# A change to a kernel

A Trainium2 kernel in raw Bass. Each change is traced through the code before it is run; then its result is given, and at the end why.

## The inputs

From the reference program:

~~~python
D_MODEL = 1024
BATCH = 1
SEQ = 512
DEPTH = 1
CTX_LEN = 256
GRID_W = 64
N_MIXERS = 3
ALPHA = (2 * DEPTH) ** 0.25
BETA = (8 * DEPTH) ** -0.25
LN_EPS = 1e-6
RMS_EPS = 1e-6
N_MOD = 6
FFN_HIDDEN = -(-8 * D_MODEL // (3 * 256)) * 256
POOL_WINDOWS = (2, 4, 8, 16)
N_POOL_GROUPS = len(POOL_WINDOWS)
POOL_GROUP_DIM = D_MODEL // N_POOL_GROUPS
HGRN_HEAD_DIM = 128
HGRN_HEADS = D_MODEL // HGRN_HEAD_DIM
HGRN_CHUNK = 64
NA_HEAD_DIM = 64
NA_HEADS = D_MODEL // NA_HEAD_DIM
NA_ROWS = 8
NA_COLS = 16
NA_QBLOCK = 16
NA_KBAND = 32
N_POOL_LAYERS = len(range(0, DEPTH, N_MIXERS))
N_HGRN_LAYERS = len(range(1, DEPTH, N_MIXERS))
N_NA_LAYERS = len(range(2, DEPTH, N_MIXERS))
DEPTH_2 = 2
N_MIXERS_2 = 2
N_MLA_LAYERS = (DEPTH_2 + 1) // N_MIXERS_2
N_HYENA_LAYERS = DEPTH_2 // N_MIXERS_2
MLA_HEADS = 8
QK_NOPE_DIM = 128
QK_ROPE_DIM = 64
V_HEAD_DIM = 128
Q_LORA_RANK = 384
KV_LORA_RANK = 256
MLA_IN_DIM = Q_LORA_RANK + KV_LORA_RANK + QK_ROPE_DIM
ROPE_THETA = 10000.0
def setup_inputs(seed=0):
    out = dict(first_inputs(seed))
    for name, value in second_inputs(seed + 1).items():
        if name != "x":
            out[name + "_2"] = value
    return out
def setup_inputs(seed=0):
    import zlib
    import numpy as np
    out = dict(_drawn_inputs(seed))
    spreads = {}
    factors = {'pool_scale': 8.0,
     'mla_g_q_2': 8.0,
     'mla_g_kv_2': 8.0,
     'hy_freq_2': 3.381,
     'ln2_g_2': 2.762,
     'hy_d_bias_2': 2.853,
     'ln2_b_2': 5.025}
    for name, (base, spread) in spreads.items():
        noise = np.random.default_rng([zlib.crc32(name.encode()), seed]).standard_normal(out[name].shape)
        drawn = base * np.exp(spread * noise) if base else spread * noise
        out[name] = __import__('jax').numpy.asarray(drawn.astype(out[name].dtype))
    for name, factor in factors.items():
        out[name] = (out[name] * factor).astype(out[name].dtype)
    return out
~~~

## The kernel

This version passes the check below. Parts that the changes do not touch are left out, as marked.

~~~python
import math
from contextlib import ExitStack
import numpy as np
import concourse.bass as bass
from concourse import mybir
F32 = mybir.dt.float32
F32R = mybir.dt.float32r
I32 = mybir.dt.int32
ACT = mybir.ActivationFunctionType
ALU = mybir.AluOpType
AX_X = mybir.AxisListType.X
P = 128
T = 512
D = 1024
KD = D // P
FF = 2816
KF = FF // P
# ... lines 18 to 20 left out
KQ, KKV = RQ // P, RKV // P
# ... lines 22 to 24 left out
ALPHA_1 = 2.0 ** 0.25
# ... lines 26 to 56 left out
class Signals:
    def __init__(self, new):
        self.w_landed = [new("w_landed_even"), new("w_landed_odd")]
        self.w_hi = new("w_hi")
        self.w_lo = new("w_lo")
        self.w_used = new("w_used")
# ... lines 63 to 78 left out
        self.mod_in = [new(f"mod_in{i}") for i in range(MOD_OWN + MOD_SHARED)]
        self.mod_used = new("mod_used")
        self.affine = new("affine")
        self.mlp = new("mlp")
        self.sin_arg = new("sin_arg")
        self.hid = new("hid")
        self.fsd_cleared = new("fsd_cleared")
# ... lines 86 to 93 stand in the diff
        self.pooled = new("pooled")
        self.diff = new("diff")
        self.diff_whole = new("diff_whole")
        self.diff_hi = new("diff_hi")
        self.diff_lo = new("diff_lo")
        self.x_scaled = new("x_scaled")
        self.pool_done = new("pool_done")
        self.x_ready = new("x_ready")
# ... lines 102 to 173 left out
        self.odd_part = new("odd_part")
        self.minus_part = new("minus_part")
        self.plus_part = new("plus_part")
# ... lines 177 to 189 left out
        self.nc, self.at = nc, at
# ... lines 191 to 194 left out
class Buffers:
    def __init__(self, nc, ctx):
        self.ps = ctx.enter_context(nc.psum_tensor("ps", [P, 8, 512], F32))
        low = -(-nc.sbuf_base // 64) * 64
        sb = Place(nc, low)
        self.X = sb("x_residual", [P, KD, T])
# ... lines 201 to 204 left out
        self.WH = sb("w_hi", [P, 2, CHUNK], F32R)
        self.WL = sb("w_lo", [P, 2, CHUNK], F32R)
        self.w_slots = [(self.WH[:, i, :], self.WL[:, i, :]) for i in range(2)]
        self.PV = sb("params", [P, N_PARAMS])
        self.MOD = sb("mod_x", [P, 48])
        self.AFF = sb("affine", [P, 7, 2, KD])
# ... lines 211 to 218 left out
        sb = Place(nc, norm_at)
# ... lines 220 to 223 left out
        sb = Place(nc, stage_at)
# ... lines 225 to 230 left out
        sb = Place(nc, stage_at + 14 * 4 * T)
        for e in range(2):
            self.w_slots.append(tuple(sb(f"w_{part}_extra{e}", [P, CHUNK], F32R)[:, :] for part in ("hi", "lo")))
        sb = Place(nc, norm_at)
        self.band = sb("pool_band", [P, 12, BAND])
        assert sb.at <= norm_at + 4 * 4 * T
        self.hx, self.hidn = self.val, self.x_sum
        sb = Place(nc, stage_at)
        self.MW = sb("mod_ring", [P, 3, D])
        self.c_row = sb("silu_c_row", [P, D])
        self.fw1 = sb("fw1", [HY_EMB, HY_W])
        self.fws = sb("fw23_bias_freq", [HY_W, 2 * HY_W + 4])
        self.fsd = sb("fw_out_sum_diff", [P, 2, 2, D])
# ... lines 244 to 250 stand in the diff
        assert sb.at <= nc.sbuf_usable_end
        self.mod_slots = ([self.MW[:, i, :] for i in range(3)] + [self.MW2[:, i, :] for i in range(MOD_OWN - 3)] +
                          [self.x_tok[:, i, :] for i in range(MOD_SHARED)])
        sb = Place(nc, odd_at)
        self.zt = sb("positions_features", [HY_EMB, T])
        self.red = sb("sin_turns", [HY_W, T])
        self.fwo = self.val[0:HY_W, :, :].rearrange("p (o d h) t -> p o d (h t)", o=2, d=2)
        self.tab = Place(nc, table_at)("dft_table", [P, 16, P])
        sb = Place(nc, norm_at)
        self.QH = sb("q_hi", [P, 6, T], F32R)
        self.QL = sb("q_lo", [P, 6, T], F32R)
        sb.at = max(sb.at, stage_at)
# ... lines 263 to 284 left out
        sb = Place(nc, heads_at)
# ... lines 286 to 288 left out
        sb = Place(nc, norm_at)
# ... lines 290 to 292 left out
        sb.at = max(sb.at, stage_at)
# ... lines 294 to 299 left out
        sb = Place(nc, y_at)
# ... lines 301 to 315 left out
        at, n = PARAMS[name]
# ... lines 317 to 319 left out
        at, n = PARAMS[name]
# ... lines 321 to 323 left out
    def norms(self):
        AFF, par_all = self.AFF, self.par_all
        return (
            (EPS_1, (AFF[:, 1, 0, :], AFF[:, 1, 1, :]), (AFF[:, 2, 0, :], AFF[:, 2, 1, :])),
            (EPS_1, (par_all("ln_g1"), par_all("ln_b1")), (ALPHA_2, AFF[:, 3, 1, :])),
            (EPS_2, (par_all("a_g0"), par_all("a_b0")), (ALPHA_2, AFF[:, 4, 1, :])),
            (EPS_2, (par_all("f_g0"), par_all("f_b0")), (ALPHA_2, AFF[:, 5, 1, :])),
            (EPS_2, (par_all("a_g1"), par_all("a_b1")), (ALPHA_2, AFF[:, 6, 1, :])),
            (EPS_2, None, (par_all("f_g1"), par_all("f_b1"))),
        )
MOD_ORDER = (1, 0, 2, 3, 4, 5)
MOD_LATE = 40
MOD_OWN, MOD_SHARED = 5, 4
MOD_READS = (16, 24, 40, 48)
# ... lines 338 to 351 stand in the diff
    return v // 4, v % 4 // 2, v % 2
def dft_block(kind, parity, k, f):
    return ((kind * 2 + parity) * 2 + k) * 2 + f
def weight_slots():
    slots, last, at = [], [0, 0], 0
    for c in range(N_CHUNKS):
        if c in EXTRA:
            slots.append((2 + EXTRA[c], c - 2 - EXTRA[c]))
        else:
            slots.append((at % 2, last[at % 2]))
            last[at % 2] = c + 1
            at += 1
    return slots
WEIGHT_SLOTS = weight_slots()
def down_tile(S, f, m):
    if m % 4 == 3:
        return S.w_used, FIRST_CHUNK[FFNS[f][1]] + (m + 1) * KF // 8
    return S.down_done, 6 * f + m + 1 - m // 4
# ... lines 370 to 383 stand in the diff
    def mark(self, instruction):
        instruction.then_inc(self.sem, 1)
        self.n += 1
        return self.n
def tensor_program(PE, B, S):
    ps, AH, AL = B.ps, B.AH, B.AL
    def mm3(o, lh, ll, rh, rl, start, stop, **kw):
        PE.matmul(o, lh, rh, start=start, stop=False, **kw)
        PE.matmul(o, lh, rl, start=False, stop=False, **kw)
        return PE.matmul(o, ll, rh, start=False, stop=stop, **kw)
    def chunk(c):
        PE.wait_ge(S.w_lo, c + 1)
        return [part.rearrange("p (b m) -> p b m", m=P) for part in B.weights(c)]
    def linear(c, bank, rh, rl):
# ... lines 398 to 400 left out
        ins.then_inc(S.w_used, 1)
    def three_with_norm(c, i):
        blocks = []
        for k in range(KD):
            PE.wait_ge(S.ln_lo, 8 * i + k + 1)
            for m in range(3):
                if k == 0:
                    blocks.append(chunk(c + m))
                wh, wl = blocks[m]
                ins = mm3(ps[:, m, :], wh[:, k, :], wl[:, k, :], AH[:, k, :], AL[:, k, :], k == 0, k == KD - 1)
                if k == KD - 1:
# ... lines 412 to 445 stand in the diff
                ins = PE.matmul(ps[:, POOL_BANKS[k], BAND_AT[s]:BAND_AT[s] + BAND], B.x_tok[:, s, k * P:(k + 1) * P],
# ... lines 447 to 461 stand in the diff
                a = 2 * (m // 2) + k
                PE.wait_ge(S.diff_lo, 4 * cc + a + 1)
                ins = mm3(ps[:, POOL_BANKS[tile], :], wh[:, 2 * m + k, :], wl[:, 2 * m + k, :], AH[:, a, :], AL[:, a, :],
                          k == 0, k == 1)
            if m == 3:
                ins.then_inc(S.w_used, 1)
            else:
                ins.then_inc(S.pool_done, 1)
    def first_norm_mean():
        PE.wait_ge(S.x_ready, 7)
        for k in range(KD):
            if k == KD - 1:
                PE.wait_ge(S.x_ready, KD)
            ins = PE.matmul(ps[:, 7, :], B.mean_w[:, :], B.X[:, k, :], start=(k == 0), stop=(k == KD - 1))
        ins.then_inc(S.ln_mean, 1)
    def start():
# ... lines 478 to 487 left out
        taps(0)
        PE.wait_ge(S.fw_sums, 2)
        taps(1)
        PE.wait_ge(S.dft_in, 16)
        unit(0)
        taps(2)
# ... lines 494 to 519 stand in the diff
            ins = PE.matmul(ps[:, 7, 4 * slot + q:4 * slot + q + 1], data[:, q * P:(q + 1) * P], B.mean_w[:, 0:1],
                            start=(start and q == 0), stop=False, skip_group_check=True)
        return ins
    def inverse_rows_of(i):
        PE.wait_ge(S.ln_power, i + 1)
        for q in range(4):
            ins = PE.matmul(ps[:, RSTD_BANKS[i], q * P:(q + 1) * P], B.stat[:, 1, q:q + 1].broadcast_to([P, P]),
                            B.ident[:, :], start=True, stop=True, skip_group_check=True)
# ... lines 528 to 531 left out
    def keep_busy(c, n):
        high, _ = B.weights(c)
        for _ in range(n):
            PE.matmul(ps[:, 2, :], high[:, 0:P], high[:, 0:T], start=True, stop=True)
    def norm(i):
        follows = AFTER_NORM[i]
        if follows is not None:
            c = FIRST_CHUNK[follows]
            chunk(c)
            PE.wait_ge(S.x_ready, 8 * i + 3)
# ... lines 542 to 552 left out
    def out_linear(name, i, rh, rl, first=0):
        for m in range(first, KD):
            wh, wl = chunk(FIRST_CHUNK[name] + m)
            if m in (4, 5):
                PE.wait_ge(S.x_ready, 8 * i + m - 3)
# ... lines 558 to 562 left out
            ins.then_inc(S.w_used, 1)
    def ffn(f, i):
# ... lines 565 to 585 left out
        after = i + 1
        for m in range(KD):
            if m >= 2:
                PE.wait_ge(S.x_ready, 8 * after + m - 1)
            for k in range(KF):
# ... lines 591 to 599 left out
                if block % 8 == 7:
                    ins.then_inc(S.w_used, 1)
                elif k == KF - 1:
                    ins.then_inc(S.down_done, 1)
    def attention():
        base = FIRST_CHUNK["mla_in"]
        def sum_squares(m):
            bank, first = (6, m == 0) if m < KQ else (7, m == KQ)
# ... lines 608 to 636 left out
        def queries(c, h):
            ins = projected(c + h // 2, h % 2, h)
            if h % 2:
                ins.then_inc(S.w_used, 1)
# ... lines 641 to 737 left out
    def hyena():
# ... lines 739 to 761 left out
        def forward(half, f):
# ... lines 763 to 766 left out
            elif half == 0 or f == 0:
                PE.wait_ge(S.minus_part, 2 * s)
                PE.wait_ge(S.plus_part, 2 * s)
# ... lines 770 to 779 left out
        def invert(half, f):
            s = 2 * half + f
            if f == 0:
                PE.wait_ge(S.minus_part, min(4 * half + 6, 16))
                PE.wait_ge(S.plus_part, min(4 * half + 6, 16))
# ... lines 785 to 787 left out
            high, low = product_slot(B, s)
# ... lines 789 to 842 left out
        for low in (0, 4):
            for m, (wh, wl) in enumerate(blocks):
# ... lines 845 to 848 left out
                if low:
                    ins.then_inc(S.w_used, 1)
# ... lines 851 to 870 left out
def scalar_program(SC, B, S):
    ps, X, AH = B.ps, B.X, B.AH
    def w_hi(c):
        if c >= N_CHUNKS:
            return
        if WEIGHT_SLOTS[c][1]:
            SC.wait_ge(S.w_used, WEIGHT_SLOTS[c][1])
        SC.wait_ge(S.w_landed[c % 2], 16 * (c // 2 + 1))
        SC.activation(B.weights(c)[0], B.WR[:, c % 2, :], ACT.Copy).then_inc(S.w_hi, 1)
    def start():
# ... lines 881 to 883 left out
        SC.dma_start(B.tab[:, :, :], B.a["dft_fwd"]).then_inc(S.dft_in, 16)
# ... lines 885 to 887 left out
        SC.activation(B.c_row[:, :], B.c_row[:, :], ACT.Silu).then_inc(S.silu_c, 1)
        SC.wait_ge(S.consts_made, 6)
        for layer in range(3):
            SC.wait_ge(S.sin_arg, layer + 1)
            SC.activation(B.hidn[0:HY_W, :], B.flt[0:HY_W, 0, 0, :], ACT.Sin).then_inc(S.hid, 1)
# ... lines 893 to 903 stand in the diff
                          bias=B.MOD[:, k:k + 1]).then_inc(S.diff_whole, 1)
        def diff_hi(k):
            SC.wait_ge(S.diff_whole, k + 1)
# ... lines 907 to 939 stand in the diff
        def first_hi(k):
# ... lines 941 to 967 stand in the diff
        if k < LEAD:
            SC.wait_ge(S.ln_centred, KD + LEAD * (i - 1) + k + 1)
        else:
            SC.wait_ge(S.x_ready, 8 * i + k + 1)
# ... lines 972 to 974 left out
    def norm(i):
# ... lines 976 to 980 left out
        if to_a is None:
            for k in range(KD):
                SC.wait_ge(S.ln_scaled, 8 * i + k + 1)
                SC.activation(X[:, k, :], B.val[:, k, :], ACT.Identity,
                              bias=keep[1][:, k:k + 1]).then_inc(S.ln_keep, 1)
            return
        for k in range(KD + 1):
            if k < KD:
                SC.wait_ge(S.ln_scaled, 8 * i + k + 1)
                SC.activation(AH[:, k, :], B.val[:, k, :], ACT.Identity,
                              bias=to_a[1][:, k:k + 1]).then_inc(S.ln_hi, 1)
            if k == 6:
                w_hi(FIRST_CHUNK[AFTER_NORM[i]] + 3)
            if k:
                SC.activation(X[:, k - 1, :], B.val[:, k - 1, :], ACT.Identity, scale=keep[0],
                              bias=keep[1][:, k - 1:k]).then_inc(S.ln_keep, 1)
    def ffn(f):
# ... lines 998 to 1000 left out
        def first(j):
            c, u = base + 2 * j, j % 2
            SC.wait_ge(S.w_used, c + 1)
# ... lines 1004 to 1007 left out
            else:
                if j >= 2:
                    SC.wait_ge(S.hidden, KF * f + j - 1)
                SC.activation(B.CA[:, u, :], ps[:, 2 * u, :], ACT.Copy,
                              scale=B.par(conv, 3 * j + 1)).then_inc(S.cv_mid, 1)
        def second(j):
# ... lines 1014 to 1016 left out
            SC.wait_ge(S.w_used, c + 1)
            SC.activation(B.CG[:, u, :], ps[:, 2 * u + 1, :], ACT.Copy,
                          scale=B.par(conv, 3 * KF + 3 * j + 1)).then_inc(S.cv_mid, 1)
# ... lines 1020 to 1024 left out
        if f == 0:
            for k in range(KD):
                SC.wait_ge(S.ln_scaled_x, k + 1)
                SC.activation(X[:, k, :], X[:, k, :], ACT.Identity,
                              bias=B.AFF[:, 2, 1, k:k + 1]).then_inc(S.ln_keep, 1)
# ... lines 1030 to 1058 left out
    def attention():
        base = FIRST_CHUNK["mla_in"]
        for m in range(6):
            if m in (0, 1, 5):
                w_hi(base + (4, 5, None, None, None, 6)[m])
            SC.wait_ge(S.w_used, base + m + 1)
            SC.activation(B.LAT[:, m, :], ps[:, m, :], ACT.Copy).then_inc(S.lat, 1)
# ... lines 1066 to 1075 left out
        def lat_hi(m):
            SC.wait_ge(S.lat_norm, m + 1)
            SC.activation(AH[:, m, :], B.LAT[:, m, :], ACT.Copy).then_inc(S.lat_hi, 1)
        def rotated_hi(n, dst, src):
            SC.wait_ge(S.rotated, n)
            SC.activation(dst, src, ACT.Copy).then_inc(S.rotated_hi, 1)
        def q_hi(c, h):
            SC.wait_ge(S.w_used, c + h // 2 + 1)
            SC.activation(B.QH[:, h, :], ps[:, h, :], ACT.Copy).then_inc(S.q_hi, 1)
# ... lines 1085 to 1146 left out
    def hyena():
        base = FIRST_CHUNK["hy_in"]
        def mid(m):
# ... lines 1150 to 1152 left out
            SC.activation(B.U[:, m, :], ps[:, branch_bank(m), :], ACT.Copy,
                          scale=B.par("hy_short", 3 * m + 1)).then_inc(S.branch_mid, 1)
# ... lines 1155 to 1161 left out
        def table_hi(t):
# ... lines 1163 to 1165 left out
            SC.activation((B.FH, B.IH)[t][:, :, :].rearrange("p a b -> p (a b)"), B.raw_tabs[:, 1 - t, :],
                          ACT.Copy).then_inc(S.tables_hi, 1)
        def z_hi(half, part):
            for q in (2 * part, 2 * part + 1):
# ... lines 1170 to 1177 left out
                SC.activation(B.ZS[half][0][:, q, :], ps[:, turn_bank(half, q), :], ACT.Copy).then_inc(S.z_hi, 1)
        def odd_parts(half, f):
            s = 2 * half + f
            SC.wait_ge(S.freq, s + 1)
            if s:
                SC.wait_ge(S.plus_part, 2 * s)
            SC.activation(B.OD[:, 0, :], ps[:, 3, :], ACT.Copy).then_inc(S.odd_part, 1)
            SC.activation(B.OD[:, 1, :], ps[:, 5, :], ACT.Copy).then_inc(S.odd_part, 1)
        def prod_hi(half, f):
            s = 2 * half + f
            high, _ = product_slot(B, s)
            for i, (part, dst) in enumerate(PRODUCT_SUMS):
# ... lines 1190 to 1194 left out
                SC.activation(high[:, part, :], X[:, dst, :], ACT.Copy).then_inc(S.prod_hi, 1)
        def out_hi(m):
            SC.wait_ge(S.gated, 8 + m + 1)
            if m == 0:
                SC.wait_ge(S.w_used, base + 24)
            SC.activation(AH[:, m, :], B.U[:, m, :], ACT.Copy).then_inc(S.out_hi, 1)
# ... lines 1201 to 1259 left out
def gpsimd_program(GP, B, S):
    own = Chain(S.pool_self)
    def w_lo(c):
        GP.wait_ge(S.w_hi, c + 1)
        high, low = B.weights(c)
        GP.tensor_tensor(low, B.WR[:, c % 2, :], f32(high),
                         ALU.subtract).then_inc(S.w_lo, 1)
    def half_lo(c, half):
        GP.wait_ge(S.w_hi, c + 1)
        high, low = B.weights(c)
        cols = slice(half * CHUNK // 2, (half + 1) * CHUNK // 2)
        return GP.tensor_tensor(low[:, cols], B.WR[:, c % 2, cols], f32(high[:, cols]), ALU.subtract)
    def w_los(name, skip=0):
        n = dict(STREAM)[name]
        for c in range(FIRST_CHUNK[name] + skip, FIRST_CHUNK[name] + n):
            w_lo(c)
    def power(row):
        return GP.tensor_tensor(B.stat[:, row + 1, :], B.stat[:, row, :], B.minus_half[:, :], ALU.pow)
    def start():
        GP.memset(B.fsd[:, :, :, :], 0.0).then_inc(S.fsd_cleared, 1)
        def pool_lo(cc):
            for a in range(4):
                k = 4 * cc + a
# ... lines 1283 to 1297 stand in the diff
        if late:
            own.mark(half_lo(FIRST_CHUNK[AFTER_NORM[i]] + 1, 0))
        GP.wait_ge(S.ln_stat, i + 1)
        power(0).then_inc(S.ln_power, 1)
        if late:
            half_lo(FIRST_CHUNK[AFTER_NORM[i]] + 1, 1).then_inc(S.w_lo, 1)
            w_lo(FIRST_CHUNK[AFTER_NORM[i]] + 2)
            w_lo(FIRST_CHUNK[AFTER_NORM[i]] + 3)
# ... lines 1306 to 1312 left out
    def attention():
        base = FIRST_CHUNK["mla_in"]
        w_lo(base + 4)
        GP.wait_ge(S.rms_var, 1)
# ... lines 1317 to 1319 left out
        GP.wait_ge(S.rms_var, 2)
# ... lines 1321 to 1324 left out
    def hyena():
        base = FIRST_CHUNK["hy_in"]
        def minus_cos(half, f):
            s = 2 * half + f
            GP.wait_ge(S.minus_part, 2 * s + 2)
            GP.wait_ge(S.filter_in, 16 * (s + 1))
            own.mark(GP.tensor_tensor(B.X[:, 6, :], B.X[:, 2, :], B.KS[:, 1, :], ALU.mult))
            t = own.mark(GP.tensor_tensor(B.X[:, 7, :], B.X[:, 3, :], B.KS[:, 3, :], ALU.mult))
            GP.wait_ge(S.pool_self, t)
            GP.tensor_tensor(B.X[:, 6, :], B.X[:, 6, :], B.X[:, 7, :], ALU.subtract).then_inc(S.v_cos, 1)
        def minus_sin():
            own.mark(GP.tensor_tensor(B.X[:, 2, :], B.X[:, 2, :], B.KS[:, 3, :], ALU.mult))
            t = own.mark(GP.tensor_tensor(B.X[:, 3, :], B.X[:, 3, :], B.KS[:, 1, :], ALU.mult))
            GP.wait_ge(S.pool_self, t)
            GP.tensor_tensor(B.X[:, 2, :], B.X[:, 2, :], B.X[:, 3, :], ALU.add).then_inc(S.v_sin, 1)
# ... lines 1340 to 1387 left out
def vector_program(VE, B, S):
    ps, X, AH, AL = B.ps, B.X, B.AH, B.AL
    own = Chain(S.dve_self)
# ... lines 1391 to 1399 left out
    AFF, par_all = B.AFF, B.par_all
    def mod_tile(t):
# ... lines 1402 to 1405 left out
        VE.tensor_tensor_reduce(out=src, in0=src, in1=B.c_row[:, :], scale=1.0, scalar=0.0, op0=ALU.mult,
                                op1=ALU.add, accum_out=B.MOD[:, m:m + 1]).then_inc(S.mod_used, 1)
    def mod_read(step):
        low, high = ((0,) + MOD_READS)[step], MOD_READS[step]
        VE.wait_ge(S.mod_used, high)
# ... lines 1411 to 1416 left out
        if step == 0:
            VE.tensor_scalar(AFF[:, 0, 0, :], B.mod(1), 1.0, None, ALU.add).then_inc(S.affine, 1)
# ... lines 1419 to 1432 left out
    def mod_tiles(low, high):
        for t in range(low, high):
            mod_tile(t)
            if t + 1 in MOD_READS:
                mod_read(MOD_READS.index(t + 1))
    def start():
# ... lines 1439 to 1446 left out
        for layer in range(3):
            VE.wait_ge(S.mlp, layer + 1)
            arg = B.flt[0:HY_W, 0, 0, :]
            at = 2 * HY_W
            after(own.mark(VE.tensor_scalar(arg, ps[0:HY_W, 0, :], B.fws[:, at + layer:at + layer + 1],
                                            B.fws[:, at + 3:at + 4], ALU.add, ALU.mult)))
            reduced(arg, B.red[:, :]).then_inc(S.sin_arg, 1)
            if layer == 0:
                kept_rows()
                VE.wait_ge(S.silu_c, 1)
                mod_tiles(0, 1)
            else:
                VE.wait_ge(S.fw_out_in, 16)
# ... lines 1460 to 1543 stand in the diff
        var, d2, sums = B.stat[:, 0, :], B.stat[:, 1, :], B.stat[:, 2:4, :].rearrange("p a b -> p (a b)")
        def shifted(k):
            return own.mark(VE.tensor_tensor(X[:, k, :], X[:, k, :], ps[:, 6, :], ALU.subtract))
        marks = {}
        early = 3
        if i:
            VE.wait_ge(S.ln_turned, i + 1)
            after(own.mark(VE.tensor_copy(sums, ps[:, 7, 0:8])))
            after(own.mark(VE.tensor_tensor(d2, B.stat[:, 3, :], B.stat[:, 3, :], ALU.mult)))
            VE.scalar_tensor_tensor(out=var, in0=B.stat[:, 2, :], scalar=eps, in1=d2, op0=ALU.add,
                                    op1=ALU.subtract).then_inc(S.ln_stat, 1)
# ... lines 1555 to 1558 left out
        gain, bias = to_a if to_a is not None else keep
# ... lines 1560 to 1562 left out
        def low(k):
            VE.wait_ge(S.ln_hi, 8 * i + k + 1)
            VE.scalar_tensor_tensor(out=AL[:, k, :], in0=B.val[:, k, :], scalar=bias[:, k:k + 1],
                                    in1=f32(AH[:, k, :]), op0=ALU.add, op1=ALU.subtract).then_inc(S.ln_lo, 1)
# ... lines 1567 to 1581 left out
    def gather(i, done, banks, factor=None):
        def add(m):
            VE.wait_ge(*done(m))
            return VE.scalar_tensor_tensor(out=X[:, m, :], in0=ps[:, banks[m], :],
                                           scalar=1.0 if factor is None else factor[:, m:m + 1], in1=X[:, m, :],
                                           op0=ALU.mult, op1=ALU.add).then_inc(S.x_ready, 1)
        def add_square(k):
# ... lines 1589 to 1591 left out
            VE.tensor_tensor(B.sq_sum[:, :], B.sq[:, 0, :] if k == 1 else B.sq_sum[:, :], B.sq[:, k % 4, :],
                             ALU.add).then_inc(S.sq_added, 1)
        VE.wait_ge(S.ln_keep, 8 * i)
        for m in range(LEAD):
            add(m)
            if m:
                VE.wait_ge(S.x_ready, 8 * i + m + 1)
# ... lines 1599 to 1617 left out
        VE.wait_ge(S.x_ready, 8 * i + 7)
# ... lines 1619 to 1621 left out
        VE.wait_ge(S.x_ready, 8 * i + 8)
        after(partial)
        VE.tensor_tensor(B.x_sum[:, :], B.x_sum[:, :], X[:, 7, :], ALU.add).then_inc(S.y_sum, 1)
        add_square(7)
    def conv_taps(dst, bank, name, k):
        after(own.mark(VE.scalar_tensor_tensor(out=dst[:, 1:T], in0=ps[:, bank, 0:T - 1], scalar=B.par(name, k),
                                               in1=dst[:, 1:T], op0=ALU.mult, op1=ALU.add)))
        return VE.scalar_tensor_tensor(out=dst[:, 0:T - 1], in0=ps[:, bank, 1:T], scalar=B.par(name, k + 2),
                                       in1=dst[:, 0:T - 1], op0=ALU.mult, op1=ALU.add)
    def ffn(f, i):
# ... lines 1632 to 1639 left out
        def second(j):
            u = j % 2
            if conv is None:
                VE.wait_ge(S.gate, j + 1)
                VE.wait_ge(S.w_used, base + 2 * j + 2)
                VE.tensor_tensor(B.HF[:, u, :], B.CG[:, u, :], ps[:, 2 * u + 1, :], ALU.mult).then_inc(S.hidden, 1)
            else:
# ... lines 1647 to 1650 left out
                VE.tensor_tensor(B.HF[:, u, :], B.CG[:, u, :], B.CA[:, u, :], ALU.mult).then_inc(S.hidden, 1)
            VE.wait_ge(S.hidden, KF * f + j + 1)
            after(own.mark(VE.tensor_copy(B.HH[:, j, :], B.HF[:, u, :])))
            VE.tensor_tensor(B.HL[:, j, :], B.HF[:, u, :], f32(B.HH[:, j, :]), ALU.subtract).then_inc(S.hidden_lo, 1)
        if f == 0:
            VE.wait_ge(S.spec_out[0], 128)
            VE.wait_ge(S.spec_out[1], 128)
# ... lines 1658 to 1675 left out
        after(own.mark(VE.scalar_tensor_tensor(out=B.turns, in0=angle, scalar=-1.0, in1=angle,
                                               op0=ALU.mult, op1=ALU.max)))
# ... lines 1678 to 1770 left out
    def hyena():
# ... lines 1772 to 1780 left out
        def z_lo(half, part):
            high, low = B.ZS[half]
# ... lines 1783 to 1786 left out
        def butterfly(half, f):
            s = 2 * half + f
            VE.wait_ge(S.odd_part, 2 * s + 2)
            if s:
                VE.wait_ge(S.prod_hi, 4 * s)
                VE.wait_ge(S.v_sin, s)
                VE.wait_ge(S.prod_lo, 4 * s)
            else:
                VE.wait_ge(S.x_spilled, 16 * KD)
            VE.tensor_tensor(X[:, 2, :], ps[:, 2, :], B.OD[:, 0, :], ALU.subtract).then_inc(S.minus_part, 1)
            VE.tensor_tensor(X[:, 3, :], ps[:, 4, :], B.OD[:, 1, :], ALU.subtract).then_inc(S.minus_part, 1)
            VE.tensor_tensor(X[:, 0, :], ps[:, 2, :], B.OD[:, 0, :], ALU.add).then_inc(S.plus_part, 1)
            VE.tensor_tensor(X[:, 1, :], ps[:, 4, :], B.OD[:, 1, :], ALU.add).then_inc(S.plus_part, 1)
# ... lines 1800 to 1810 left out
        def sums(half, f, low=0, high=4):
# ... lines 1812 to 1817 left out
        def prod_lo(half, f):
            s = 2 * half + f
            high, low = product_slot(B, s)
# ... lines 1821 to 1824 left out
        def out_lo(m):
            VE.wait_ge(S.out_hi, m + 1)
            VE.tensor_tensor(AL[:, m, :], B.U[:, m, :], f32(AH[:, m, :]), ALU.subtract).then_inc(S.out_lo, 1)
        def gate(half, m):
# ... lines 1829 to 1833 left out
            VE.tensor_tensor(view(B.U[:, 4 * n + m, :]), y, view(B.U[:, 8 * (order + 1) + 4 * n + m, :]),
                             ALU.mult).then_inc(S.gated, 1)
# ... lines 1836 to 1933 left out
def sync_program(SP, B, S, a, out):
    def fetch(c):
        if c >= 2:
            SP.wait_ge(S.w_lo, c - 1)
        SP.dma_start(B.WR[:, c % 2, :], a["w_stream"][c]).then_inc(S.w_landed[c % 2], 16)
    def fetches(low, high):
        for c in range(low, high):
            fetch(c)
    def modulation(low, high):
        for t in range(low, high):
            slot, _, before = MOD_PLACES[t]
            if before is not None:
                SP.wait_ge(S.mod_used, before + 1)
            if MOD_BEHIND_TOKENS <= t < MOD_BEHIND_TOKENS + MOD_SHARED:
                SP.wait_ge(S.pooled, 8)
            SP.dma_start(B.mod_slots[slot], a["mod_t"][t]).then_inc(S.mod_in[slot], 16)
# ... lines 1950 to 1956 stand in the diff
        SP.dma_start(dst[:, :], a[name]).then_inc(S.hy_small_in, 16)
# ... lines 1958 to 1984 stand in the diff
    spectrum_out(6)
    fetches(6, 8)
    spectrum_out(7)
    fetch(8)
    modulation(MOD_LATE + 3, MOD_LATE + 5)
    fetches(9, 11)
    modulation(MOD_LATE + 5, MOD_LATE + 7)
    fetches(11, 13)
    modulation(MOD_LATE + 7, 48)
    base = FIRST_CHUNK["mla_in"]
    fetches(13, base + 4)
    SP.wait_ge(S.ln_shift, 1)
    SP.dma_start(B.swap[:, :], a["rope_swap"]).then_inc(S.rope_in, 16)
    SP.dma_start(B.rc[:, :], a["rope_consts"]).then_inc(S.rope_in, 16)
    SP.dma_start(B.posi, a["positions"].broadcast_to([P, T])).then_inc(S.rope_in, 16)
    base_h = FIRST_CHUNK["hy_in"]
    fetches(base + 4, base_h + 4)
    SP.wait_ge(S.ln_shift, 3)
    for t, name in enumerate(("dft_fwd", "dft_inv")):
        SP.dma_start(B.raw_tabs[:, 1 - t, :], a[name].rearrange("p a b -> p (a b)")).then_inc(S.tables_in[t], 16)
    fetch(base_h + 4)
    SP.wait_ge(S.ln_keep, 32)
    for k in range(KD):
        SP.dma_start(a["x_spill"][k], B.X[:, k, :]).then_inc(S.x_spilled, 16)
    def filter_step(s):
        if s:
            SP.wait_ge(S.filter_read, s)
            SP.wait_ge(S.v_sin, s)
        else:
            SP.wait_ge(S.spec_out[0], 128)
            SP.wait_ge(S.spec_out[1], 128)
            SP.wait_ge(S.ln_lo, 32)
        half, f = divmod(s, 2)
        SP.dma_start(B.KS[:, :, :], a["spectra"][half // 2, half % 2, f]).then_inc(S.filter_in, 16)
# ... lines 2019 to 2036 left out
    SP.wait_ge(S.prod_lo, 32)
    SP.wait_ge(S.prod_hi, 32)
    for k in range(KD):
        SP.dma_start(B.X[:, k, :], a["x_spill"][k]).then_inc(S.x_back, 16)
    fetches(base_o + 3, N_CHUNKS)
    for k in range(KD):
        SP.wait_ge(S.ln_keep, 40 + k + 1)
        SP.dma_start(out[k * P:(k + 1) * P, :], B.X[:, k, :]).then_inc(S.stored, 16)
    SP.wait_ge(S.stored, 16 * KD)
def build_program(nc, a, out):
    with ExitStack() as ctx:
        S = Signals(lambda name: ctx.enter_context(nc.semaphore("s_" + name)))
        B = Buffers(nc, ctx)
        B.a = a
# ... lines 2051 to 2063 left out
    for kind, fn in enumerate((np.cos, np.sin)):
        for parity in range(2):
# ... lines 2066 to 2143 left out
def taps(w):
    return w.reshape(3, -1, P).transpose(2, 1, 0).reshape(P, -1)
# ... lines 2146 to 2189 left out
~~~

## The check

Each version is built for the chip and then run in the instruction-level simulator with its race detector on. The run must end, and the outputs must be finite and agree with the reference within bounds. A version can fail by a data race, a semaphore race, a deadlock, NaN or inf, wrong values, a read of memory that it has not written, or a refusal by the build. The simulator fills memory that was never written with NaN and refuses most reads of bytes that still belong to an earlier tile.

## Change 1, to the kernel above

~~~diff
--- before.py
+++ after.py
@@ -86,8 +86,10 @@
         self.fw_sums = new("fw_sums")
         self.taps = new("taps")
         self.decayed = new("decayed")
+        self.even = new("even")
+        self.even_copied = new("even_copied")
         self.spectrum = new("spectrum")
-        self.odd_copied = new("odd_copied")
+        self.plus_copied = new("plus_copied")
         self.bfly = new("bfly")
         self.spec_out = [new(f"spec_out{i}") for i in range(2)]
         self.pool_in = new("pool_in")
@@ -244,7 +246,7 @@
         self.decay = sb("decay", [P, 4, T])
         self.flt = sb("filter_taps", [P, 2, 4, T])
         odd_at = sb.at
-        self.odd = sb("odd_spectrum", [P, 2, T])
+        self.even = sb("even_spectrum", [P, 2, T])
         self.kspec = sb("filter_spectra", [P, 2, 4, T])
         self.x_tok = sb("x_tokens", [P, MOD_SHARED, D])
         self.MW2 = sb("mod_ring_more", [P, MOD_OWN - 3, D])
@@ -338,14 +340,12 @@
 BAND = P + 2 * PAD
 BAND_AT = (0, P - PAD, 2 * P - PAD, T - BAND)
 BAND_KIND = (0, 1, 1, 2)
-TAP_ORDER = (2, 3, 0, 1)
 LEAD = 5
 AFTER_NORM = ("up_1", "mla_in", "up_2", "hy_in", "up_3", None)
 OUT_BANKS = (0, 1, 2, 3, 0, 1, 4, 5)
 RSTD_BANKS = (7, 3, 3, 3, 3, 3)
-POOL_BANKS = (7, 5) * 4
+POOL_BANKS = (7, 6) * 4
 EXTRA = {FIRST_CHUNK[name] + 2 + e: e for name in AFTER_NORM[:5] for e in range(2)}
-DFT_GROUPS = ((0, 1), (0, 0), (1, 0), (1, 1))
 def f32(ap):
     return ap.bitcast(F32)
 def unit_parts(v):
@@ -370,14 +370,14 @@
 def mod_places():
     own, every = MOD_OWN, MOD_OWN + MOD_SHARED
     slots = [t % every for t in range(own + every)] + [t % own for t in range(10)]
-    slots += [(own + t) % every for t in range(MOD_LATE - len(slots))] + [own + t % 3 for t in range(48 - MOD_LATE)]
+    slots += [t % every for t in range(MOD_LATE - len(slots))] + [own + (t + 2) % 3 for t in range(48 - MOD_LATE)]
     places, last = [], {}
     for t, slot in enumerate(slots):
         places.append((slot, slots[:t].count(slot), last.get(slot)))
         last[slot] = t
     return places
 MOD_PLACES = mod_places()
-MOD_BEHIND_TOKENS = 2 * MOD_OWN + MOD_SHARED + 10
+MOD_BEHIND_TOKENS = 3 * MOD_OWN + MOD_SHARED + 10
 class Chain:
     def __init__(self, sem):
         self.sem, self.n = sem, 0
@@ -412,34 +412,30 @@
                     ins.then_inc(S.w_used, 1)
     def taps(v):
         n, order, kind = unit_parts(v)
-        for at, q in enumerate(TAP_ORDER):
+        for q in range(4):
             if v:
-                PE.wait_ge(S.decayed, 4 * v - 3 + at)
+                PE.wait_ge(S.decayed, 4 * v - 3 + q)
             PE.matmul(ps[:, q, :], B.hidn[:, q * P:(q + 1) * P], B.fsd[:, kind, order, n * 512:(n + 1) * 512],
                       start=True, stop=True).then_inc(S.taps, 1)
-    def transform(v, group):
-        f, parity = DFT_GROUPS[group]
-        kind = v % 2
-        bank = 5 if parity else 4 + 2 * f
-        if group == 0:
-            PE.wait_ge(S.bfly, 4 * v) if v else None
-        if group == 3:
-            PE.wait_ge(S.odd_copied, 2 * v + 1)
+    def transform(v, parity, f):
+        if parity:
+            PE.wait_ge(S.even_copied, 2 * v + f + 1)
+        elif v:
+            PE.wait_ge(S.plus_copied, 2 * v + f - 1)
         for k in range(2):
-            b = dft_block(kind, parity, k, f)
             q = 2 * parity + k
-            PE.wait_ge(S.decayed, 4 * v + TAP_ORDER.index(q) + 1)
-            ins = PE.matmul(ps[:, bank, :], B.tab[:, b, :], B.flt[:, v % 2, q, :], start=(k == 0), stop=(k == 1))
-        ins.then_inc(S.spectrum, 1)
+            PE.wait_ge(S.decayed, 4 * v + q + 1)
+            ins = PE.matmul(ps[:, 4 + f, :], B.tab[:, dft_block(v % 2, parity, k, f), :], B.flt[:, v % 2, q, :],
+                            start=(parity == 0 and k == 0), stop=(k == 1), skip_group_check=True)
+        ins.then_inc(S.spectrum if parity else S.even, 1)
     def unit(v):
-        for group in range(4):
-            transform(v, group)
+        for parity in range(2):
+            for f in range(2):
+                transform(v, parity, f)
     def pool_windows():
         PE.wait_ge(S.x_tok_in, 16)
         PE.wait_ge(S.band_in, 16)
         for k in range(KD):
-            if k == 1:
-                PE.wait_ge(S.odd_copied, 6)
             if k >= 2:
                 PE.wait_ge(S.diff, k - 1)
             for s in range(4):
@@ -447,15 +443,12 @@
                                 B.band[:, 4 * BAND_KIND[s] + k // 2, :], start=(s == 0), stop=(s == 3),
                                 skip_group_check=True)
             ins.then_inc(S.pooled, 1)
-    def pool_linear(cc, v):
+    def pool_linear(cc):
         wh, wl = chunk(cc)
         for m in range(4):
             tile = 4 * cc + m
-            if m < 2:
-                PE.wait_ge(S.diff, 8)
-                PE.wait_ge(S.odd_copied, 2 * v + 2)
-                if cc:
-                    PE.wait_ge(S.x_ready, 3 + m)
+            if tile < 2:
+                PE.wait_ge(S.diff, 7 + tile)
             else:
                 PE.wait_ge(S.x_ready, tile - 1)
             for k in range(2):
@@ -494,26 +487,26 @@
         unit(1)
         taps(3)
         unit(2)
+        taps(4)
+        unit(3)
         pool_windows()
-        taps(4)
-        PE.wait_ge(S.diff, 8)
-        unit(3)
-        pool_linear(0, 3)
         taps(5)
-        PE.wait_ge(S.x_ready, 4)
         unit(4)
-        pool_linear(1, 4)
+        pool_linear(0)
         taps(6)
+        unit(5)
+        pool_linear(1)
+        taps(7)
         first_norm_mean()
-        PE.wait_ge(S.x_ready, 8)
-        unit(5)
-        taps(7)
+        unit(6)
+        transform(7, 0, 0)
+        transform(7, 0, 1)
         PE.wait_ge(S.ln_centred, 8)
         PE.wait_ge(S.sq_added, 7)
         columns(0, B.sq_sum, True).then_inc(S.ln_turned, 1)
-        unit(6)
+        transform(7, 1, 0)
         inverse_rows_of(0)
-        unit(7)
+        transform(7, 1, 1)
         PE.wait_ge(S.decayed, 32)
     def columns(slot, data, start):
         for q in range(4):
@@ -893,11 +886,25 @@
         for k in range(KD):
             SC.dma_start(X[:, k, :], B.a["xT"][k * P:(k + 1) * P, :]).then_inc(S.x_in, 16)
         SC.dma_start(B.band[:, :, :], B.a["pool_band"]).then_inc(S.band_in, 16)
-        def odd_part(v, f):
-            SC.wait_ge(S.spectrum, 4 * v + (1, 4)[f])
+        def even_part(v, f):
+            SC.wait_ge(S.even, 2 * v + f + 1)
             if v:
-                SC.wait_ge(S.bfly, 4 * v)
-            SC.activation(B.odd[:, f, :], ps[:, 5, :], ACT.Copy).then_inc(S.odd_copied, 1)
+                SC.wait_ge(S.bfly, 2 * v + f - 1)
+            SC.activation(B.even[:, f, :], ps[:, 4 + f, :], ACT.Copy).then_inc(S.even_copied, 1)
+        def plus_part(v, f):
+            SC.wait_ge(S.spectrum, 2 * v + f + 1)
+            if v >= 2:
+                SC.wait_ge(S.spec_out[v % 2], 32 * (v // 2))
+            SC.activation(B.kspec[:, f, 2 * (v % 2), :], ps[:, 4 + f, :], ACT.Copy).then_inc(S.plus_copied, 1)
+        def copies(v):
+            even_part(v, 0)
+            even_part(v, 1)
+            plus_part(v, 0)
+            plus_part(v, 1)
+        def pool_in(low, high):
+            for k in range(low, high):
+                SC.activation(B.hx[:, k, :], X[:, k, :], ACT.Identity, bias=B.MOD[:, k:k + 1],
+                              scale=B.AFF[:, 0, 0, k:k + 1]).then_inc(S.pool_in, 1)
         def diff_whole(k):
             SC.wait_ge(S.diff, k + 1)
             SC.activation(B.hx[:, k, :], B.hx[:, k, :], ACT.Identity,
@@ -907,33 +914,34 @@
             if k >= 4:
                 SC.wait_ge(S.w_used, 1)
             SC.activation(AH[:, k % 4, :], B.hx[:, k, :], ACT.Copy).then_inc(S.diff_hi, 1)
-        odd_part(0, 0)
-        odd_part(0, 1)
-        odd_part(1, 0)
-        odd_part(1, 1)
         w_hi(0)
         w_hi(1)
-        odd_part(2, 0)
+        copies(0)
+        copies(1)
         SC.wait_ge(S.x_in, 16 * KD)
         SC.wait_ge(S.affine, 1)
         SC.wait_ge(S.fw_sums, 2)
+        pool_in(0, 2)
+        even_part(2, 0)
+        pool_in(2, 4)
+        even_part(2, 1)
+        pool_in(4, KD)
+        plus_part(2, 0)
+        plus_part(2, 1)
         for k in range(KD):
-            SC.activation(B.hx[:, k, :], X[:, k, :], ACT.Identity, bias=B.MOD[:, k:k + 1],
-                          scale=B.AFF[:, 0, 0, k:k + 1]).then_inc(S.pool_in, 1)
-        odd_part(2, 1)
+            SC.activation(X[:, k, :], X[:, k, :], ACT.Copy, scale=ALPHA_1).then_inc(S.x_scaled, 1)
+        copies(3)
         for k in range(4):
             diff_whole(k)
             diff_hi(k)
         for k in range(4, KD):
             diff_whole(k)
-        odd_part(3, 0)
-        for k in range(KD):
-            SC.activation(X[:, k, :], X[:, k, :], ACT.Copy, scale=ALPHA_1).then_inc(S.x_scaled, 1)
-        odd_part(3, 1)
+        copies(4)
         for k in range(4, KD):
             diff_hi(k)
-        odd_part(4, 0)
-        odd_part(4, 1)
+        w_hi(2)
+        copies(5)
+        w_hi(3)
         def first_square(k):
             SC.wait_ge(S.ln_centred, k + 1)
             SC.activation(B.sq[:, k, :] if k < 4 else B.val[:, k, :], X[:, k, :], ACT.Square).then_inc(S.ln_square, 1)
@@ -941,27 +949,28 @@
             SC.wait_ge(S.ln_scaled, k + 1)
             SC.activation(AH[:, k, :], B.val[:, k, :], ACT.Identity,
                           bias=B.AFF[:, 1, 1, k:k + 1]).then_inc(S.ln_hi, 1)
-        w_hi(2)
-        w_hi(3)
+        even_part(6, 0)
+        SC.wait_ge(S.decayed, 32)
+        w_hi(4)
+        even_part(6, 1)
         first_square(0)
         first_square(1)
-        odd_part(5, 0)
-        for k in range(2, KD):
+        plus_part(6, 0)
+        first_square(2)
+        first_square(3)
+        plus_part(6, 1)
+        for k in range(4, KD):
             first_square(k)
-        odd_part(5, 1)
-        odd_part(6, 0)
-        SC.wait_ge(S.decayed, 32)
-        w_hi(4)
-        odd_part(6, 1)
+        even_part(7, 0)
+        even_part(7, 1)
+        SC.wait_ge(S.spectrum, 14)
+        w_hi(5)
+        plus_part(7, 0)
         first_hi(0)
-        first_hi(1)
-        odd_part(7, 0)
-        first_hi(2)
-        first_hi(3)
-        odd_part(7, 1)
-        SC.wait_ge(S.spectrum, 28)
-        w_hi(5)
-        SC.wait_ge(S.spectrum, 32)
+        plus_part(7, 1)
+        for k in range(1, 4):
+            first_hi(k)
+        SC.wait_ge(S.spectrum, 16)
         for k in range(4, KD):
             first_hi(k)
     def square(i, k):
@@ -1283,15 +1292,19 @@
                 GP.wait_ge(S.diff_hi, k + 1)
                 GP.tensor_tensor(B.AL[:, a, :], B.hx[:, k, :], f32(B.AH[:, a, :]),
                                  ALU.subtract).then_inc(S.diff_lo, 1)
+        GP.wait_ge(S.mod_used, 5)
         w_lo(0)
+        GP.wait_ge(S.mod_used, 11)
         w_lo(1)
         pool_lo(0)
         pool_lo(1)
         w_lo(2)
+        GP.wait_ge(S.mod_used, 37)
         w_lo(3)
+        GP.wait_ge(S.mod_used, 40)
+        w_lo(4)
         GP.wait_ge(S.ln_stat, 1)
         power(0).then_inc(S.ln_power, 1)
-        w_lo(4)
         w_lo(5)
     def norm(i):
         late = AFTER_NORM[i] is not None
@@ -1460,84 +1473,84 @@
                 VE.wait_ge(S.fsd_cleared, 1)
                 VE.tensor_tensor(B.fsd[0:HY_W, layer - 1, :, :], B.fwo[:, :, 0], B.fwo[:, :, 1],
                                  (ALU.add, ALU.subtract)[layer - 1]).then_inc(S.fw_sums, 1)
-        def decay_tile(v, at):
-            q = TAP_ORDER[at]
-            VE.wait_ge(S.taps, 4 * v + at + 1)
+        def decay_tile(v, q):
+            VE.wait_ge(S.taps, 4 * v + q + 1)
             VE.tensor_tensor(B.flt[:, v % 2, q, :], ps[:, q, :], B.decay[:, q, :], ALU.mult).then_inc(S.decayed, 1)
         def decays(v):
             VE.wait_ge(S.decay_in[v // 4], 16)
             if v >= 2:
-                VE.wait_ge(S.spectrum, 4 * v - 4)
-            for at in range(4):
-                decay_tile(v, at)
+                VE.wait_ge(S.spectrum, 2 * v - 2)
+            for q in range(4):
+                decay_tile(v, q)
         def difference(k):
             VE.wait_ge(S.pooled, k + 1)
             VE.wait_ge(S.pool_in, k + 1)
             VE.scalar_tensor_tensor(out=B.hx[:, k, :], in0=ps[:, POOL_BANKS[k], :], scalar=AFF[:, 0, 0, k:k + 1],
                                     in1=B.hx[:, k, :], op0=ALU.mult, op1=ALU.subtract).then_inc(S.diff, 1)
-        def pooled_tiles(cc):
-            for m in range(4 * cc, 4 * cc + 4):
-                if m % 4 == 3:
-                    VE.wait_ge(S.w_used, cc + 1)
-                else:
-                    VE.wait_ge(S.pool_done, 3 * cc + m % 4 + 1)
-                VE.wait_ge(S.x_scaled, m + 1)
-                VE.scalar_tensor_tensor(out=X[:, m, :], in0=ps[:, POOL_BANKS[m], :], scalar=AFF[:, 0, 1, m:m + 1],
-                                        in1=X[:, m, :], op0=ALU.mult, op1=ALU.add).then_inc(S.x_ready, 1)
+        def pooled_tile(m):
+            if m % 4 == 3:
+                VE.wait_ge(S.w_used, m // 4 + 1)
+            else:
+                VE.wait_ge(S.pool_done, m - m // 4 + 1)
+            VE.wait_ge(S.x_scaled, m + 1)
+            VE.scalar_tensor_tensor(out=X[:, m, :], in0=ps[:, POOL_BANKS[m], :], scalar=AFF[:, 0, 1, m:m + 1],
+                                    in1=X[:, m, :], op0=ALU.mult, op1=ALU.add).then_inc(S.x_ready, 1)
         def butterfly(v):
             kind = v % 2
             for f in range(2):
-                VE.wait_ge(S.odd_copied, 2 * v + f + 1)
-                VE.wait_ge(S.spectrum, 4 * v + (2, 3)[f])
+                VE.wait_ge(S.plus_copied, 2 * v + f + 1)
                 if v >= 2:
                     VE.wait_ge(S.spec_out[kind], 32 * (v // 2))
-                VE.tensor_tensor(B.kspec[:, f, 2 * kind, :], ps[:, 4 + 2 * f, :], B.odd[:, f, :],
-                                 ALU.add).then_inc(S.bfly, 1)
-                VE.tensor_tensor(B.kspec[:, f, 2 * kind + 1, :], ps[:, 4 + 2 * f, :], B.odd[:, f, :],
-                                 ALU.subtract).then_inc(S.bfly, 1)
+                VE.scalar_tensor_tensor(out=B.kspec[:, f, 2 * kind + 1, :], in0=B.even[:, f, :], scalar=2.0,
+                                        in1=B.kspec[:, f, 2 * kind, :], op0=ALU.mult,
+                                        op1=ALU.subtract).then_inc(S.bfly, 1)
         VE.wait_ge(S.hid, 3)
         VE.wait_ge(S.decay_in[0], 16)
-        for at in range(4):
-            decay_tile(0, at)
-            mod_tiles(at + 1, at + 2)
+        for q in range(4):
+            decay_tile(0, q)
+            mod_tiles(q + 1, q + 2)
         decays(1)
-        mod_tiles(5, 8)
+        mod_tiles(5, 9)
         butterfly(0)
+        mod_tiles(9, 11)
         decays(2)
-        mod_tiles(8, 13)
+        mod_tiles(11, 15)
         butterfly(1)
-        mod_tiles(13, 16)
+        mod_tiles(15, 16)
         decays(3)
+        mod_tiles(16, 20)
         butterfly(2)
-        for k in range(KD):
-            difference(k)
-        mod_tiles(16, 20)
         decays(4)
         mod_tiles(20, 24)
         butterfly(3)
-        pooled_tiles(0)
+        for k in range(KD):
+            difference(k)
         decays(5)
-        mod_tiles(24, 28)
+        mod_tiles(24, 29)
         butterfly(4)
-        pooled_tiles(1)
-        mod_tiles(28, 32)
+        for m in range(4):
+            pooled_tile(m)
+        mod_tiles(29, 31)
         decays(6)
-        mod_tiles(32, 34)
+        mod_tiles(31, 35)
+        butterfly(5)
+        for m in range(4, KD):
+            pooled_tile(m)
+        mod_tiles(35, 37)
+        decays(7)
+        mod_tiles(37, MOD_LATE)
         VE.wait_ge(S.ln_mean, 1)
         for k in range(KD):
             VE.tensor_tensor(X[:, k, :], X[:, k, :], ps[:, 7, :], ALU.subtract).then_inc(S.ln_centred, 1)
-        butterfly(5)
         for k in range(1, KD):
             VE.wait_ge(S.ln_square, k + 1)
             if k > 1:
                 VE.wait_ge(S.sq_added, k - 1)
             VE.tensor_tensor(B.sq_sum[:, :], B.sq[:, 0, :] if k == 1 else B.sq_sum[:, :],
                              B.sq[:, k, :] if k < 4 else B.val[:, k, :], ALU.add).then_inc(S.sq_added, 1)
-        decays(7)
+        butterfly(6)
         VE.wait_ge(S.ln_turned, 1)
         VE.tensor_scalar(B.stat[:, 0, :], ps[:, 7, 0:4], EPS_1, None, ALU.add).then_inc(S.ln_stat, 1)
-        mod_tiles(34, MOD_LATE)
-        butterfly(6)
         norm(0, lambda: butterfly(7))
     def norm(i, amid=None):
         eps, to_a, keep = B.norms()[i]
@@ -1950,7 +1963,7 @@
     def spectrum_out(v):
         n, order, kind = unit_parts(v)
         for f in range(2):
-            SP.wait_ge(S.bfly, 4 * v + 2 * f + 2)
+            SP.wait_ge(S.bfly, 2 * v + f + 1)
             SP.dma_start(a["spectra"][order, n, f, :, 2 * kind:2 * kind + 2, :],
                          B.kspec[:, f, 2 * kind:2 * kind + 2, :]).then_inc(S.spec_out[kind], 16)
     for dst, name in ((B.zt, "hy_z"), (B.fw1, "hy_fw1"), (B.fws, "hy_small")):
@@ -1958,27 +1971,29 @@
     SP.dma_start(B.c_row[:, :], a["c_row"].broadcast_to([P, D])).then_inc(S.row_in, 16)
     SP.dma_start(B.PV[:, :], a["params"]).then_inc(S.params_in, 16)
     every = MOD_OWN + MOD_SHARED
-    modulation(0, every)
+    modulation(0, 6)
+    fetches(0, 2)
+    modulation(6, every)
     SP.dma_start(B.ident[:, :], a["identity"]).then_inc(S.ident_in, 16)
     modulation(every, every + MOD_OWN)
     spectrum_out(0)
+    modulation(14, 16)
     SP.wait_ge(S.mod_used, every)
     SP.dma_start(B.x_tok[:, :, :], a["x_tokens"]).then_inc(S.x_tok_in, 16)
-    fetches(0, 2)
-    modulation(14, 18)
+    modulation(16, 19)
     spectrum_out(1)
-    modulation(18, 21)
+    modulation(19, 21)
     SP.wait_ge(S.decayed, 16)
     SP.dma_start(B.decay[:, :, :], a["decay"][1]).then_inc(S.decay_in[1], 16)
+    modulation(21, 25)
     spectrum_out(2)
-    modulation(24, 28)
-    modulation(21, 24)
-    modulation(28, 33)
+    modulation(25, MOD_BEHIND_TOKENS)
     spectrum_out(3)
+    modulation(MOD_BEHIND_TOKENS, 33)
     fetches(2, 4)
-    modulation(33, 37)
+    modulation(33, 38)
     spectrum_out(4)
-    modulation(37, 40)
+    modulation(38, MOD_LATE)
     spectrum_out(5)
     fetches(4, 6)
     modulation(MOD_LATE, MOD_LATE + 3)
~~~

### Trace

1. The diff in order.
 - Signals: `even`, `even_copied`, `plus_copied` are added and `odd_copied` goes.
 - Buffers: `B.odd` becomes `B.even`, same shape and address.
 - Constants: `POOL_BANKS` goes from (7,5) to (7,6); `TAP_ORDER` and `DFT_GROUPS` go.
 - `mod_places` and `MOD_BEHIND_TOKENS`: new slot rotation, boundary 29.
 - Tensor queue: `taps`, `transform`, `unit`, pool waits, order of `start`; banks 4 to 7.
 - Scalar queue: `even_part`, `plus_part`, new order around `w_hi`, squares and `first_hi`.
 - GpSimd: waits on `mod_used`, and `w_lo(4)` ahead of `power(0)`.
 - Vector: `decays`, `pooled_tile`, `butterfly` with even and plus, new order.
 - Sync: `spectrum_out` counts, order of `fetches` and `modulation`.

2. Names and space. `B.even` is `[P, 2, T]`, as `odd` was, so no later address moves. `zt` and `red` alias it at `odd_at`. The first `even_part(0,0)` waits for `even` 1, which needs decayed taps, which need `hid` 3 and so the finished MLP. Two semaphores net are added; the total cannot be formed here. Uses of the old names or old counts in left-out lines cannot be checked.

3. Does accumulation survive the read in the middle? Parity 0, k=0 has `start=(parity == 0 and k == 0)`, so it clears the bits of bank 4+f and overwrites. k=1 adds. Scalar copies the even sum out. Parity 1 has start False throughout, so it adds to set bits and leaves even+odd. The Trainium skill's PSUM page permits a synchronised read of a partial sum within a group. f=0 and f=1 use separate banks, so neither start clears the other's bits.

4. Bank 4/5 handshakes. v=0, f=0: the odd matmuls wait `even_copied` 1. v=3, f=1: parity 0 waits `plus_copied` 6, the sixth copy being (2,1); parity 1 waits `even_copied` 8. v=7, f=0: `plus_copied` 13 is (6,0); `even_copied` 15 is (7,0). Scalar waits `even` 2v+f+1 and `spectrum` 2v+f+1, both incremented in the same f order. Write and read of a bank never overlap.

5. SBUF reuse. `even_part(v,f)` waits `bfly` 2v+f-1, the butterfly (v-1,f). `plus_part(2,f)` waits `spec_out[0]` 32, both stores of v=0; v=7 waits `spec_out[1]` 96, the stores of 1, 3 and 5. Could a later store fill the count? `spectrum_out(v)` waits for the butterfly of v, which follows that plus copy, so no. The butterfly gives 2*even-(even+odd)=even-odd in the minus slot. Its reads are covered: `plus_copied` follows `spectrum`, which follows `even_copied`. All operands are SBUF fp32, legal for Vector.

6. Decay tiles. `decays(v)` waits `spectrum` 2v-2, all of unit v-2: v=2 gives 2, v=7 gives 12. `taps(v)` waits `decayed` 4v-3+q, bank q read for v-1. With order q=0..3 on both sides, `transform` waits 4v+q+1. Each count names its tile.

7. Pool banks. k=0 takes bank 7 and k=1 bank 6, neither now used by a transform; k>=2 waits `diff` k-1. `pool_linear`: tile 0 waits diff 7 (k=6, bank 7), tile 1 diff 8 (k=7, bank 6), tile 4 `x_ready` 3, tile 7 `x_ready` 6. `pooled_tile`: m=0 waits `pool_done` 1, m=4 waits 4, m=6 waits 6; m=3 and 7 take `w_used` 1 and 2. `first_norm_mean` rewrites bank 7 after `x_ready` 7, the read of tile 6. `columns` comes after `ln_centred` 8, and `inverse_rows_of(0)` after `ln_power`, which follows the read of the variance.

8. Modulation slots: t=0..13 take 0..8,0..4; t=14..23 take 0..4 twice; t=24..28 take 0..4; t=29..32 take 5..8; t=33..39 take 0..6; t=40..47 take 7,5,6,7,5,6,7,5. First use of slots 5..8 after the tokens is t=29, equal to 3*5+4+10=29, so the `pooled` 8 wait covers exactly 29..32. Token load waits `mod_used` 9. t=40 waits 32 (slot 7, t=31), t=41 waits 39, t=42 waits 40.

9. Does Sync block Vector? t=14,15 wait 10,11; Vector reaches 11 before `decays(2)`. Tiles 16..18 wait 12..14, before `spectrum_out(1)`, and Vector has 15 before `butterfly(1)`. t=19,20 wait 15,16. t=24 waits 20, reached before `butterfly(2)`; t=28 waits 24, before `butterfly(3)`. Then `pooled` 8 needs differences after `butterfly(3)`, whose store wait `spec_out[1]` 32 is already issued. t=37 waits 29, before `butterfly(4)`; t=39 waits 31. Each is met.

10. Mid-cycle: `taps(5)` follows `pool_windows`, and Vector runs the differences before `decays(5)`. `pool_linear(0)` tile 2 needs `x_ready` 1 after `butterfly(4)`, whose `unit(4)` precedes it on the Tensor queue and whose `copies(4)` precede `diff_hi(4)`. `w_hi(2)` needs fetch 2, issued after pooled 8, and `w_used` 1. `w_hi(3)` needs `w_used` 2 and follows `copies(5)`, so `butterfly(5)` and tiles 4,5 proceed.

11. GpSimd: `w_lo(3)` waits `mod_used` 37; fetch 5 waits `w_lo` 4; tiles to 37 were requested before. `w_lo(4)` now precedes `power(0)` and waits 40 and `w_hi` 5. `w_hi(4)` needs `decayed` 32 and fetch 4 (`w_lo` 3). Vector passes both before its `ln_mean` wait, so no cycle forms.

12. The tail. `transform(7,0,1)` waits `plus_copied` 14, behind `first_square(3)`, needing only `ln_centred`. Squares finish before `even_part(7,0)`, so `sq_added` 7 is reached; `butterfly(6)` then gives bfly 14 for `even_part(7,1)`. `plus_part(7,1)` stands behind `first_hi(0)`, needing `ln_scaled` 1. The place of `amid` inside `norm` is left out; the old queue needed `ln_scaled` 4 before its last odd copy, so `amid` follows at least four scaled tiles, and the new demand is weaker. Low parts before it also close: `spectrum` 16 needs no butterfly 7.

13. Extra weight slots. `w_hi(4)` keeps `decayed` 32, covering `fsd` and `decay`. `w_hi(5)` waits `spectrum` 14, all of unit 6, the same point as 28 under four increments per unit. `first_hi(4)` waits 16, the old 32. Later writers of banks 4,5 in the feed-forward sit behind `ln_lo` 8, hence `ln_hi` 8, hence behind `plus_part(7,1)` on Scalar's FIFO.

14. Weighing. No fault is found on the printed lines. The riskiest new access is the parity-1 accumulation into a bank Scalar has just read, closed by `PE.wait_ge(S.even_copied, 2 * v + f + 1)` and start False. The remaining doubt lies in left-out uses of old counts. The forecast is a pass.

Verdict before the run: it passes the check (chance of passing: 85 in 100).

### Result

The version passed the check. It also gave the right result on a Trainium2 chip.

## Why change 1 passed

A near version failed with a data race:

~~~text
PsumBankConflict: PSUM bank conflict (core 0): Activation READ(ps) and the earlier DVE READ(ps) both use PSUM bank 4, partitions 0-31, and nothing orders them: the earlier instruction is DVE instruction #62 and engine Activation is only synchronized with DVE instructions through #47.
[cut]
~~~

From that version to this one:

~~~diff
--- before.py
+++ after.py
@@ -422,5 +422,4 @@
             PE.wait_ge(S.even_copied, 2 * v + f + 1)
         elif v:
-            PE.wait_ge(S.bfly, 2 * v + f - 1)
             PE.wait_ge(S.plus_copied, 2 * v + f - 1)
         for k in range(2):
@@ -1500,9 +1499,10 @@
             kind = v % 2
             for f in range(2):
-                VE.wait_ge(S.spectrum, 2 * v + f + 1)
+                VE.wait_ge(S.plus_copied, 2 * v + f + 1)
                 if v >= 2:
                     VE.wait_ge(S.spec_out[kind], 32 * (v // 2))
                 VE.scalar_tensor_tensor(out=B.kspec[:, f, 2 * kind + 1, :], in0=B.even[:, f, :], scalar=2.0,
-                                        in1=ps[:, 4 + f, :], op0=ALU.mult, op1=ALU.subtract).then_inc(S.bfly, 1)
+                                        in1=B.kspec[:, f, 2 * kind, :], op0=ALU.mult,
+                                        op1=ALU.subtract).then_inc(S.bfly, 1)
         VE.wait_ge(S.hid, 3)
         VE.wait_ge(S.decay_in[0], 16)
@@ -1965,5 +1965,4 @@
         for f in range(2):
             SP.wait_ge(S.bfly, 2 * v + f + 1)
-            SP.wait_ge(S.plus_copied, 2 * v + f + 1)
             SP.dma_start(a["spectra"][order, n, f, :, 2 * kind:2 * kind + 2, :],
                          B.kspec[:, f, 2 * kind:2 * kind + 2, :]).then_inc(S.spec_out[kind], 16)
~~~

The easiest place to break was the reading of bank 4+f after `spectrum`. Scalar copies even+odd out with `SC.activation(B.kspec[:, f, 2 * (v % 2), :], ps[:, 4 + f, :], ACT.Copy)`. In the near version Vector also read `in1=ps[:, 4 + f, :]`, and both queues waited for `spectrum` 2v+f+1 (and, for v>=2, the same `spec_out` count), neither for the other. Nothing ordered the two reads. The message reports this kind of pair: Activation READ and DVE READ on bank 4, so f=0. It prints no source lines, so `plus_part` against `butterfly` is the likely pair.

The deciding rule is in the message and in the Trainium skill's PSUM page: two engines may not use one bank and quadrant at once, reads against reads included.

Here `VE.wait_ge(S.plus_copied, 2 * v + f + 1)` puts Vector after the copy, and Vector takes the sum from `B.kspec` in SBUF. Scalar is then the only reader of the spectrum banks.

The two dropped waits are covered. Tensor needs only `plus_copied` before it overwrites the bank, since Vector no longer reads it. Sync's `bfly` wait implies `plus_copied`, because each butterfly waits for that copy.

The partial sum is protected separately by `PE.wait_ge(S.even_copied, 2 * v + f + 1)`.

The trace in hindsight. The forecast was right. Step 5 decided it: the butterfly's wait for `plus_copied` and its all-SBUF operands. Step 4 checked Tensor writes against Scalar reads only. No step asked whether two readers could meet in one bank, and step 14 ranked the parity-1 accumulation as the riskiest access, while the near version failed on a read pair.

Recounted: `plus_copied` 6 is (2,1) and 13 is (6,0); `spec_out[1]` 96 is six stores of 16, two for each of v=1, 3 and 5; t=40, 41, 42 wait 32, 39, 40. 

Step 12 inferred the place of `amid`, and step 13 placed later writers of banks 4 and 5, from left-out lines. The run settles both doubts, as well as the uses of old counts left open in step 2.

To carry over. When a copy out of PSUM is added on one engine while another engine consumes the same result, check that the two reads of that bank are ordered, or that the second engine reads the SBUF copy behind the copy's semaphore.
